# A change to a kernel

A Trainium2 kernel in raw Bass. Each change is traced through the code before it is run; then its result is given, and at the end why.

## The inputs

From the reference program:

~~~python
D_MODEL = 1024
BATCH = 1
SEQ = 256
DEPTH = 2
GRID_W = 64
CTX_LEN = 256
EPS = 1e-6
N_HEADS = 8
HEAD_DIM = 64
V_DIM = 2 * HEAD_DIM
QK_W = N_HEADS * 2 * HEAD_DIM
ATTN_W = N_HEADS * V_DIM
ROPE_HALF = HEAD_DIM // 2
ROPE_BASE = 10000.0
Q_BLOCK = 128
POOL_SIZES = (2, 4, 8, 16)
N_POOL_GROUPS = 4
POOL_W = D_MODEL
POOL_G = POOL_W // N_POOL_GROUPS
CONV_W = D_MODEL
CONV_K = 3
N_BRANCH = 3
N_MOD = 6
N_KEYS = 128
N_EXPERTS = N_KEYS * N_KEYS
PEER_HEADS = 8
PEER_TOPK = 16
PEER_QDIM = 256
PEER_HALF = PEER_QDIM // 2
PEER_CHUNK = 128
Q_OFF = 0
K_OFF = Q_OFF + QK_W
V_OFF = K_OFF + QK_W
POOL_OFF = V_OFF + ATTN_W
CIN_OFF = POOL_OFF + POOL_W
CB_OFF = CIN_OFF + CONV_W
CC_OFF = CB_OFF + CONV_W
GATE_OFF = CC_OFF + CONV_W
IN_W = GATE_OFF + N_BRANCH * D_MODEL
PLE_DIM = 256
MIX_WIDTH = D_MODEL
RET_HEAD_DIM = 128
RET_HEADS = (MIX_WIDTH // 2) // RET_HEAD_DIM
RET_WIDTH = RET_HEADS * RET_HEAD_DIM
MOBA_HEAD_DIM = 128
MOBA_WIDTH = MOBA_HEADS * MOBA_HEAD_DIM
def setup_inputs(seed=0):
    out = dict(first_inputs(seed))
    for name, value in second_inputs(seed + 1).items():
        if name != "x":
            out[name + "_2"] = value
    return out
def setup_inputs(seed=0):
    import zlib
    import numpy as np
    out = dict(_drawn_inputs(seed))
    spreads = {}
    factors = {'q_norm_g': 5.734,
     'k_norm_g': 5.631,
     'lam_vecs': 2.861,
     'attn_norm_g': 4.069,
     'pool_scale': 3.441,
     'norm_g_2': 2.954,
     'ret_norm_g_2': 6.261,
     'q_norm_g_2': 8.0,
     'k_norm_g_2': 8.0,
     'ple_norm_g_2': 15.82}
    for name, (base, spread) in spreads.items():
        noise = np.random.default_rng([zlib.crc32(name.encode()), seed]).standard_normal(out[name].shape)
        drawn = base * np.exp(spread * noise) if base else spread * noise
        out[name] = __import__('jax').numpy.asarray(drawn.astype(out[name].dtype))
    for name, factor in factors.items():
        out[name] = (out[name] * factor).astype(out[name].dtype)
    return out
~~~

## The kernel

This version passes the check below. Parts that the changes do not touch are left out, as marked.

~~~python
import math
from contextlib import ExitStack
import numpy as np
import concourse.bass as bass
from concourse import mybir
F32 = mybir.dt.float32
U32 = mybir.dt.uint32
ALU = mybir.AluOpType
ACT = mybir.ActivationFunctionType
AX_X = mybir.AxisListType.X
P = 128
BANK = 512
D = 1024
KC = D // P
SEQ = 256
NT = 2
N_HEADS, HEAD_DIM = 8, 64
GRID_W = 64
EPS = 1e-6
# ... lines 20 to 22 left out
PEER_HEADS, TOPK = 8, 16
# ... lines 24 to 27 left out
RET_HEADS = 4
# ... lines 29 to 35 left out
        assert key not in self.found, key
# ... lines 37 to 42 left out
    def inc(self, ins, *key):
        self.n += self.step
        ins.then_inc(self.sem, self.step)
        if key:
            self.counts.put(key, self.n)
        return self.n
# ... lines 49 to 52 left out
        self.last = 0
    def beside(self):
        return Lane(self.name, self.e, self.ops, self.passed)
    def inc(self, ins, *key):
        self.last = self.ops.inc(ins, *key)
# ... lines 58 to 61 left out
    def wait_ge(self, of, *key):
        signal = of.ops if isinstance(of, Lane) else of
        self.until(signal, signal.counts.at(key))
# ... lines 65 to 69 left out
    def mark(self, *key):
        self.ops.counts.put(key, max(self.ops.n, 1))
# ... lines 72 to 76 left out
        for first, last, program in sides:
# ... lines 78 to 86 left out
class Kernel:
# ... lines 88 to 95 left out
        self.sp = Lane("sp", nc.sync, signal("sp_ops", 1))
        self.engines = (self.pe, self.act, self.dve, self.pool)
        self.w_in = [signal(f"weights_landed{s}", 16) for s in range(2)]
        self.row_in = [signal(f"row_landed{s}", 16) for s in range(6)]
        self.start_in = signal("start_landed", 16)
        self.c_in = signal("c_landed", 16)
        self.bmod_in = signal("b_mod_landed", 16)
# ... lines 103 to 108 left out
        self.tables_in = signal("tables_landed", 16)
        self.p_in = signal("p_landed", 16)
        self.stored = signal("stored", 16)
        self.mods_out = [signal(f"mods_stored{g}", 16) for g in range(3)]
# ... lines 113 to 121 left out
        self.xT = sb("xT", KC, BANK)
        self.w = [sb(f"w{s}", KC * BANK) for s in range(2)]
        self.big = sb("big", 4, 4 * D)
        self.merged = sb("merged", 4, D)
        self.bb = sb("bb", 16 * 256)
        self.bc = sb("bc", 6, D)
        self.tmp = sb("tmp", 4, BANK)
        self.ident = sb("ident", P)
        self.rope = sb("rope", 2, 4, 32)
        self.small = sb("small", 640)
        self.tmp2 = sb("tmp2", 4, BANK)
        self.mrow = sb("mrow", BANK)
        self.smallu = sb("smallu", 96, dt=U32)
        self.ps = ctx.enter_context(nc.psum_tensor("ps", [P, 8, BANK], F32))
# ... lines 136 to 138 left out
        self.mcol = self.small[:, 320:384]
# ... lines 140 to 143 left out
    def end(self, lane, stage):
        lane.mark("end", stage, lane.name)
    def after(self, lane, stage):
        for e in self.engines:
            lane.wait_ge(e, "end", stage, e.name)
    def load_w(self, sp, s, parts, release, *key):
        if self.w_release[s]:
            sp.wait_ge(self.pe, *self.w_release[s])
        for dst, src in parts[:-1]:
            self.w_in[s].inc(sp.e.dma_start(dst, src))
        self.w_in[s].inc(sp.e.dma_start(*parts[-1]), "w", *key)
        self.w_release[s] = release
    def wk(self, s, kc=KC):
        return self.w[s][:, 0:kc * BANK].rearrange("p (k n) -> p k n", k=kc)
    def load_row(self, sp, i, row, *key):
        n = row.shape[-1]
        self.row_in[i].inc(sp.e.dma_start(self.bc[:, i, 0:n], row.broadcast_to((P, n))), "row", *key)
    def linear_sp(self, sp, name, chunks, source, kc=KC, last=0):
        for c in range(chunks):
            self.load_w(sp, c % 2, [(self.wk(c % 2, kc), source(c))], (name, "mm", c, last), name, c)
    def linear_pe(self, pe, name, lhs, tiles, chunks, out, kc=KC, rows=P, flip=0):
        nb = len(tiles)
        for c in range(chunks):
            s = c % 2
            pe.wait_ge(self.w_in[s], "w", name, c)
            for i, tile in enumerate(tiles):
                b = (c + flip) % 2 * nb + i
                if c > 1:
                    pe.wait_ge(out, name, "out", c - 2, i)
                for k in range(kc):
                    ins = pe.e.matmul(self.ps[0:rows, b, :], lhs(k, tile), self.wk(s, kc)[:, k, :], start=k == 0, stop=k == kc - 1)
                pe.inc(ins, name, "mm", c, i)
    def transposed_pe(self, pe, name, src, n_tiles, banks=8):
        for tile in range(n_tiles):
            for half in range(2):
                i = 2 * tile + half
                if i >= banks:
                    pe.wait_ge(self.act, name, "turned", i - banks)
# ... lines 182 to 185 left out
    def transposed_act(self, act, name, n_tiles, dst, banks=8):
        for i in range(2 * n_tiles):
            act.wait_ge(self.pe, name, "turn", i)
            tile, k0 = i // 2, 4 * (i % 2)
            act.inc(act.e.copy(dst[:, k0:k0 + 4, tile * P:(tile + 1) * P],
                               self.ps[:, i % banks, :].rearrange("p (k t) -> p k t", k=4)), name, "turned", i)
    def norm_sp(self, sp, name, slots, g_row, mods):
        self.load_row(sp, slots[0], g_row, name, 0)
        if mods is not None:
            self.load_row(sp, slots[1], mods(1), name, 1)
            self.load_row(sp, slots[2], mods(0), name, 2)
    def norm_act(self, act, name, tiles):
        junk = self.tmp[:, 0:2, :].rearrange("p a b -> p (a b)")
# ... lines 199 to 201 left out
    def norm_pool(self, pool, name, n, col=8):
        s = self.small[:, col:col + n]
        pool.wait_ge(self.dve, name, "mean")
        pool.inc(pool.e.tensor_tensor(s, s, self.minus_half.broadcast_to((P, n)), ALU.pow), name, "rstd")
    def norm_dve(self, dve, name, tiles, dst, slots, modulated):
        n = len(tiles)
        gain = None
        if slots is not None:
            gain, shift = self.bc[:, slots[0], :], self.bc[:, slots[2], :]
            dve.wait_ge(self.row_in[slots[0]], "row", name, 0)
        if modulated:
            dve.wait_ge(self.row_in[slots[1]], "row", name, 1)
            dve.wait_ge(self.row_in[slots[2]], "row", name, 2)
            dve.inc(dve.x.scalar_tensor_tensor(out=gain, in0=self.bc[:, slots[1], :], scalar=1.0, in1=gain, op0=ALU.add, op1=ALU.mult))
        s = self.small[:, 8:8 + n]
        dve.wait_ge(self.act, name, "squares")
        dve.inc(dve.x.tensor_scalar(s, s, 1.0 / D, EPS, ALU.mult, ALU.add), name, "mean")
        dve.wait_ge(self.pool, name, "rstd")
        for i, tile in enumerate(tiles):
            rstd = self.small[:, 8 + i:9 + i]
            if gain is None:
                dve.inc(dve.x.tensor_scalar(dst(i), self.h[:, tile, :], rstd, None, ALU.mult))
                continue
            dve.inc(dve.x.scalar_tensor_tensor(out=dst(i), in0=self.h[:, tile, :], scalar=rstd, in1=gain, op0=ALU.mult, op1=ALU.mult))
            if modulated:
                dve.inc(dve.x.tensor_tensor(dst(i), dst(i), shift, ALU.add))
        dve.mark(name, "normed")
# ... lines 229 to 236 left out
    def start_pool(self, pool):
        pool.inc(pool.e.iota(self.smallu[:, 64:80], pattern=[[1, TOPK]], base=0, channel_multiplier=0), "iota")
# ... lines 239 to 254 stand in the diff
    def mods_stored(self, sp, l, rows):
# ... lines 256 to 293 stand in the diff
        dve.wait_ge(self.bmod_in, "b_mod")
        dve.wait_ge(self.act, "mod column", l, 3)
        dve.inc(dve.x.scalar_tensor_tensor(out=scale, in0=scale, scalar=1.0, in1=gain, op0=ALU.add, op1=ALU.mult), "mod gain", l)
    def rstd_dve(self, dve, name, tiles, dst):
        n = len(tiles)
        s = self.small[:, 8:8 + n]
        dve.wait_ge(self.act, name, "squares")
        dve.inc(dve.x.tensor_scalar(s, s, 1.0 / D, EPS, ALU.mult, ALU.add), name, "mean")
        dve.wait_ge(self.pool, name, "rstd")
# ... lines 303 to 311 left out
    def modulated(self, lane, name, l, streams, dst):
        for k in range(lane is self.dve, KC, 2):
            lane.wait_ge(self.pe, name, "turn", k)
            lane.wait_ge(self.dve, "mod gain", l)
            for i, s in enumerate(streams):
                at = 32 * l + 2 * k + s
                shift, gain = self.mcol[:, at:at + 1], self.mcol[:, at + 16:at + 17]
# ... lines 319 to 330 left out
    def mod_dve(self, dve):
        cT, sg = self.small[:, 32:48], self.small[:, 64:80]
        dve.wait_ge(self.act, "c tanh")
# ... lines 334 to 339 left out
    def norm_rope_dve(self, dve, l, tile, scratch):
        g, ss = self.small[:, 128:256], self.small[:, 256:288]
        sq = scratch[:, :, :].rearrange("p a (s d) -> p (a s) d", d=64)
        qk = self.big[:, tile, 0:2 * D].rearrange("p (s d) -> p s d", d=64)
        qk4 = self.big[:, tile, 0:2 * D].rearrange("p (a s d) -> p a s d", a=2, d=64)
        dve.wait_ge(self.gain_in, "qk gain", l)
# ... lines 346 to 348 left out
        dve.wait_ge(self.pool, "rope", l, tile, "rstd")
# ... lines 350 to 353 left out
    def k_norm_dve(self, dve, l, tile, scratch):
        ss = self.small[:, 256:272]
        sq = scratch[:, 0:2, :].rearrange("p a (s d) -> p (a s) d", d=64)
# ... lines 357 to 360 left out
        dve.wait_ge(self.pool, "rope", l, tile, "rstd")
# ... lines 362 to 368 left out
    def norm_rope_pool(self, pool, l, tile):
        n = 32 if tile < 2 else 16
        ss = self.small[:, 256:256 + n]
        pool.wait_ge(self.dve, "rope", l, tile, "mean")
# ... lines 373 to 386 left out
    def columns(self, name, l, c):
        return self.d[name][l, c].rearrange("p (k n) -> p k n", n=BANK)
# ... lines 389 to 392 left out
    def project_act(self, act, name, tiles, first, chunks, flip=0):
# ... lines 394 to 502 left out
    def gated_dve(self, dve, l, branch, tiles, product, first, scale_row=None, beside=None):
# ... lines 504 to 528 left out
        tiles = list(range(2 * streams))
# ... lines 530 to 543 left out
        tiles = list(range(2 * streams))
# ... lines 545 to 576 left out
        bank = lambda n: 2 * ((n + 2) % 4)
        for pair in range(N_HEADS // 2):
# ... lines 579 to 630 left out
        bank = lambda n: 2 * ((n + 2) % 4)
        scale = HEAD_DIM ** -0.5
# ... lines 633 to 635 left out
        for pair in range(N_HEADS // 2):
# ... lines 637 to 672 left out
        bank = lambda n: 2 * ((n + 2) % 4)
        scale = HEAD_DIM ** -0.5
# ... lines 675 to 684 left out
        for pair in range(N_HEADS // 2):
# ... lines 686 to 713 left out
        sq = self.tmp[:, 0:2, :].rearrange("p a (s d) -> p (a s) d", d=P)
        ss = self.small[:, 256:264]
# ... lines 716 to 720 left out
            dve.inc(dve.x.tensor_scalar(ss, ss, 1.0 / P, EPS, ALU.mult, ALU.add), "att norm", l, tile, "mean")
            dve.wait_ge(self.pool, "att norm", l, tile, "rstd")
# ... lines 723 to 725 left out
        ss = self.small[:, 256:264]
        for tile in range(2):
            pool.wait_ge(self.dve, "att norm", l, tile, "mean")
            pool.inc(pool.e.tensor_tensor(ss, ss, self.minus_half.broadcast_to((P, 8)), ALU.pow), "att norm", l, tile, "rstd")
# ... lines 730 to 804 left out
        pe.wait_ge(self.act, f"mT{l}", "turned", 2 * len(tiles) - 1)
# ... lines 806 to 986 left out
        for turn in range(KC):
# ... lines 988 to 994 left out
        xT, place = self.aheadT(), self.ahead_place()
        proj_w, conv_w = self.ahead_w()
        for turn in range(KC):
# ... lines 998 to 1019 left out
        for turn in range(KC):
# ... lines 1021 to 1043 left out
        for turn in range(KC):
# ... lines 1045 to 1059 left out
        plan, at, n = {"emptied": []}, first, 0
# ... lines 1061 to 1067 left out
        at, length, _ = self.plans[name][stage]
# ... lines 1069 to 1072 left out
        use = self.plans[name][stage][2] + n
# ... lines 1074 to 1080 left out
    def side_linear_sp(self, sp, name, stage, chunks, source, slots=(0, 1)):
# ... lines 1082 to 1084 left out
    def side_linear_pe(self, pe, name, stage, chunks, lhs, slots=(0, 1), first=0, n_all=None):
# ... lines 1086 to 1098 left out
    def side_copied_act(self, act, name, stage, chunks, dst, n_all=None):
# ... lines 1100 to 1115 left out
    def side_gated_pe(self, pe, name, stage, product, lhs, turned, ready=None):
# ... lines 1117 to 1165 left out
    def side_gated_dve(self, dve, name, stage, product, sg, merged, src, first, scale_row=None):
# ... lines 1167 to 1246 left out
        tmp = self.tmp[:, :, :].rearrange("p a b -> p (a b)")
        w1 = self.w[1]
        turned = lambda a: a.rearrange("p (k t) -> p k t", k=KC)
# ... lines 1250 to 1360 left out
        pool.inc(pool.e.tensor_tensor(v["ss"], v["ss"], self.minus_half.broadcast_to((P, 32)), ALU.pow), name, "q rstd")
        yield self.slot(name, "gate0", 0.02, 10)
        pool.wait_ge(self.dve, name, "o mean")
        pool.inc(pool.e.tensor_tensor(v["ss"][:, 0:16], v["ss"][:, 0:16], self.minus_half.broadcast_to((P, 16)), ALU.pow), name, "o rstd")
# ... lines 1365 to 1367 left out
        sq = v["sg"][0].rearrange("p (s d) -> p s d", d=64)
# ... lines 1369 to 1374 left out
        dve.inc(dve.x.tensor_scalar(v["ss"], v["ss"], 1.0 / 64, EPS, ALU.mult, ALU.add), name, "q mean")
# ... lines 1376 to 1379 left out
            dve.inc(dve.x.tensor_tensor(q(n), q(n), v["ss"][:, 8 * n:8 * n + 8].unsqueeze(2).broadcast_to((P, 8, 64)), ALU.mult))
            dve.inc(dve.x.tensor_tensor(q(n), q(n), v["gain"].unsqueeze(1).broadcast_to((P, 8, 64)), ALU.mult))
# ... lines 1382 to 1386 left out
        cols = lambda head: slice(head * P, (head + 1) * P)
# ... lines 1388 to 1433 left out
        bank = lambda u: self.side_bank(name, "att", 3 * (u // 2) + 1 + u % 2)
# ... lines 1435 to 1462 left out
        scale, lam = HEAD_DIM ** -0.5, self.small[:, 80:84]
# ... lines 1464 to 1478 left out
        sq, ss = v["sg"][0].rearrange("p (s d) -> p s d", d=P), v["ss"]
# ... lines 1480 to 1576 left out
        for at, (kind, e) in enumerate(self.peer_order()):
# ... lines 1578 to 1611 left out
        for at, (kind, e) in enumerate(self.peer_order()):
# ... lines 1613 to 1633 left out
        tile, cols = step // PEER_HEADS, slice(step % PEER_HEADS * TOPK, step % PEER_HEADS * TOPK + TOPK)
# ... lines 1635 to 1659 left out
        row = p["row"]
# ... lines 1661 to 1675 left out
        dve.inc(dve.x.scalar_tensor_tensor(out=g2, in0=g2, scalar=1.0, in1=x, op0=ALU.add, op1=ALU.mult), name, "weights", part)
# ... lines 1677 to 1685 left out
    def summed_dve(self, dve, name, p, tile, h):
        t = self.merged[:, tile, :]
        dve.wait_ge(self.row_in[0], "row", name, "gate")
# ... lines 1689 to 1696 left out
    def peer_dve(self, dve, l, stream, ahead=False):
        name, p = f"peer{l}{stream}", self.peer_views()
        dve.wait_ge(self.pe, f"{name} xT", "turn", 3)
# ... lines 1700 to 1705 left out
        for at, (kind, e) in enumerate(self.peer_order()):
# ... lines 1707 to 1715 left out
            if k == 0:
                if step % 2:
                    dve.wait_ge(self.pe, name, "experts turned", part)
# ... lines 1719 to 1727 left out
            row = p["ring"][:, slot, :]
            dve.inc(dve.e.tensor_tensor_reduce(out=row, in0=row, in1=p["xc"], scale=1.0, scalar=0.0, op0=ALU.mult, op1=ALU.add,
                                               accum_out=p["hid"][tile][:, e % P:e % P + 1]), name, "dot", e)
# ... lines 1731 to 1740 left out
        for at, (kind, e) in enumerate(order):
# ... lines 1742 to 1760 left out
    def bias_sp(self, sp):
# ... lines 1762 to 1767 left out
        sp.wait_ge(self.stored, "line stored")
        turned = self.merged[:, 2:4, :]
# ... lines 1770 to 1773 left out
    def bias_pe(self, pe):
        self.after(pe, "mixed1")
        pe.wait_ge(self.tables_in, "buckets")
        pe.inc(pe.e.matmul(self.ps[0:4, 0, :], self.small[0:N_BUCKETS, 32:36], self.tmp[0:N_BUCKETS, 2, :], start=True, stop=True), "line mm")
        pe.wait_ge(self.dve, "line")
    def bias_dve(self, dve):
        dve.wait_ge(self.pe, "line mm")
        dve.inc(dve.x.tensor_copy(self.tmp[0:4, 3, :], self.ps[0:4, 0, :]), "line")
        dve.wait_ge(self.stored, "line stored")
    def second_views(self):
# ... lines 1784 to 1790 stand in the diff
        for qt in range(2):
            for a in range(2):
                pe.inc(pe.e.matmul(self.ps[:, 2 * qt + a, :], self.small[:, 512:640], self.merged[:, 2 + qt, a * BANK:(a + 1) * BANK],
                                   start=True, stop=True), "bias mm", qt, a)
    def second_setup_act(self, act):
        self.after(act, "peer10")
        b4 = self.bias.rearrange("p (h q k) -> p h q k", h=4, q=2)
        for qt in range(2):
            for a in range(2):
                act.wait_ge(self.pe, "bias mm", qt, a)
# ... lines 1801 to 1806 left out
                                          pattern=[[0, 4], [-1, SEQ]], channel_multiplier=1), "masked", qt)
    def in2_cols(self, c):
# ... lines 1809 to 1845 stand in the diff
        self.linear_pe(pe, f"out2{i}", self.lhs, [0, 1], 2, self.dve)
        pe.wait_ge(self.dve, f"norm ple{i}", "normed")
# ... lines 1848 to 1878 stand in the diff
        for c in range(2):
            for t in range(2):
# ... lines 1881 to 1904 stand in the diff
        dve.wait_ge(self.tables_in, "tables 2")
        dve.wait_ge(self.act, f"in2{i}", "out", 3, 1)
        for t in range(2):
            self.rotate_dve(dve, self.big[:, t, 0:D].rearrange("p (s d) -> p s d", d=P), self.rot2[:, 0, t, :], self.rot2[:, 1, t, :], 8, 64, sc)
            qk = self.big[:, t, 2 * D:3 * D].rearrange("p (s d) -> p s d", d=P)
            dve.inc(dve.x.tensor_tensor(sc, qk, qk, ALU.mult))
            dve.inc(dve.x.reduce_sum(ss, sc, AX_X))
            dve.inc(dve.x.tensor_scalar(ss, ss, 1.0 / P, EPS, ALU.mult, ALU.add), "qk 2", i, t, "mean")
            dve.wait_ge(self.pool, "qk 2", i, t, "rstd")
            dve.inc(dve.x.tensor_tensor(qk, qk, ss.unsqueeze(2).broadcast_to((P, 8, P)), ALU.mult))
# ... lines 1915 to 1964 stand in the diff
        pool.inc(pool.e.tensor_tensor(s, s, self.minus_half.broadcast_to((P, n)), ALU.pow), *key, "rstd")
    def second_pool(self, pool, i):
        ss = self.small[:, 384:392]
# ... lines 1968 to 2001 stand in the diff
                pe.wait_ge(self.act, *key, "turned", s, 1)
                if pair:
                    pe.wait_ge(self.dve, "heads", i, pair - 1, "a", s)
# ... lines 2005 to 2008 left out
            for s in range(2):
                B = 4 * s
# ... lines 2011 to 2017 left out
                for n, terms in enumerate(([0], [0, 1])):
                    for m in terms:
                        first = pair * 256 + D + s * P
# ... lines 2021 to 2023 left out
                for n, terms in enumerate(([0], [0, 1])):
                    for m in terms:
                        first = pair * 256 + 3 * D + s * P
# ... lines 2027 to 2029 left out
    def heads2_act(self, act, i):
        for pair in range(RET_HEADS // 2):
            key = ("heads", i, pair)
            for s in range(2):
                T = self.w[s][:, 1024:2048].rearrange("p (b n) -> p b n", b=2)
# ... lines 2035 to 2040 stand in the diff
                act.wait_ge(self.dve, *key, "max", s)
                for q in range(2):
                    act.inc(act.e.activation(sm3[:, q, :], sm3[:, q, :], ACT.Exp, bias=mx[:, q:q + 1], accum_out=mx[:, 2 + q:3 + q]))
                act.mark(*key, "exp", s)
            for s in range(2):
                B = 4 * s
                act.wait_ge(self.pe, *key, "a turn", s)
                act.inc(act.e.copy(self.w[s][:, 3072:3456], self.ps[:, B, 0:384]), *key, "aT", s)
                act.wait_ge(self.pe, *key, "pv", s)
                for half in range(2):
# ... lines 2051 to 2056 stand in the diff
            for s in range(2):
                B, cols = 4 * s, slice(pair * 1024 + s * 512, pair * 1024 + (s + 1) * 512)
                sT, sm = self.w[s][:, 2048:2560], self.w[s][:, 2560:3072]
                mx = self.small[:, 400 + 8 * s:408 + 8 * s]
                dve.wait_ge(self.pe, *key, "scores", s)
                if pair:
                    dve.wait_ge(self.pe, "heads", i, pair - 1, "pv", s)
# ... lines 2064 to 2070 left out
            for s in range(2):
                sm3 = self.w[s][:, 2560:3072].rearrange("p (q k) -> p q k", q=2)
                mx = self.small[:, 400 + 8 * s:408 + 8 * s]
# ... lines 2074 to 2079 stand in the diff
        self.mods_sp(sp, 0, (2, 3))
        self.layer0_sp(sp)
        self.mods_sp(sp, 1, (2, 3))
# ... lines 2083 to 2092 left out
        sp.wait_ge(self.dve, "end", "second1", "dve")
        self.stored.inc(sp.e.dma_start(self.d["out"].rearrange("b (t p) d -> p (b t) d", p=P), self.h[:, 0:2, :]), "out")
        sp.wait_ge(self.stored, "out")
# ... lines 2096 to 2102 stand in the diff
        self.ahead_prep_pe(pe)
        self.after(pe, "ahead ready")
        together(self.peer_pe(pe, 0, 1), [(0, 512, self.ahead_pe(pe.beside()))])
# ... lines 2106 to 2114 left out
    def program_act(self):
        act = self.act
        self.mod_act(act)
# ... lines 2118 to 2124 stand in the diff
        self.after(act, "ahead ready")
        self.norm_act(act, "norm201", [2, 3])
# ... lines 2127 to 2130 left out
        act.wait_ge(self.stored, "line stored")
# ... lines 2132 to 2160 left out
    def program_pool(self):
        pool = self.pool
        self.start_pool(pool)
        pool.wait_ge(self.dve, "c silu")
# ... lines 2165 to 2191 left out
def tables():
# ... lines 2193 to 2230 left out
        L, k, cols = w.shape
# ... lines 2232 to 2249 left out
def program(nc, arrays, known):
    dram = {n: nc.dram_tensor(f"in_{n}", a.shape, mybir.dt.from_np(a.dtype), kind="ExternalInput").ap() for n, a in arrays.items()}
    dram["mods"] = nc.dram_tensor("mods", (2, 2, 6 * D), F32).ap()
    dram["ahead"] = nc.dram_tensor("ahead", (NT, P, 4 * D), F32).ap()
    dram["ahead_conv"] = nc.dram_tensor("ahead_conv", (KC, P, SEQ), F32).ap()
    dram["line"] = nc.dram_tensor("line", (4, BANK), F32).ap()
    dram["out"] = nc.dram_tensor("out_0", (1, SEQ, D), F32, kind="ExternalOutput").ap()
# ... lines 2257 to 2270 left out
~~~

## The check

Each version is built for the chip and then run in the instruction-level simulator with its race detector on. The run must end, and the outputs must be finite and agree with the reference within bounds. A version can fail by a data race, a semaphore race, a deadlock, NaN or inf, wrong values, a read of memory that it has not written, or a refusal by the build. The simulator fills memory that was never written with NaN and refuses most reads of bytes that still belong to an earlier tile.

## Change 1, to the kernel above

~~~diff
--- before.py
+++ after.py
@@ -239,16 +239,17 @@
     def start_dve(self, dve):
         dve.inc(dve.e.memset(self.minus_half, -0.5))
         dve.inc(dve.e.memset(self.root_2_pi, ROOT))
+        dve.inc(dve.e.memset(self.ps[:, 6:8, 0:P], 0.0))
         dve.wait_ge(self.pool, "iota")
         dve.inc(dve.e.tensor_copy(self.iota, self.smallu[:, 64:80]))
     def mod_place(self, l, c):
         g = (12 * l + c) % 3
-        return g, slice(32 + 32 * g, 34 + 32 * g)
+        return g, slice((1 + g) * P, (2 + g) * P)
     def mods_start_sp(self, sp):
         self.c_in.inc(sp.e.dma_start(self.small[:, 32:48].rearrange("p (k s) -> p k s", s=2), self.d["c_cols"]), "c")
         self.bmod_in.inc(sp.e.dma_start(self.ident[:, :], self.d["ident"]))
         self.bmod_in.inc(sp.e.dma_start(self.small[:, 416:432], self.d["norm1_cols"]))
-        self.bmod_in.inc(sp.e.dma_start(self.mrow[0:24, :], self.d["b_mod"].rearrange("l (c n) -> (l c) n", n=BANK)), "b_mod")
+        self.bmod_in.inc(sp.e.dma_start(self.mrow[0:96, 0:P], self.d["b_mod"].rearrange("l (c n) -> (l c) n", n=P)), "b_mod")
     def mods_sp(self, sp, l, chunks):
         for c in chunks:
             self.load_w(sp, c % 2, [(self.wk(c % 2), self.columns("w_mod", l, c))], ("mod", l, c), "mod", l, c)
@@ -256,38 +257,53 @@
         for r in rows:
             for c in (2 * r, 2 * r + 1):
                 sp.wait_ge(self.mods_out[self.mod_place(l, c)[0]], "mods", l, c)
-    def mods_pe(self, pe, l, chunks, bank=7):
+    def mods_pe(self, pe, l, chunks, turn=2):
         cT = self.small[:, 32:48]
+        def turned(c):
+            pe.wait_ge(self.act, "mod copied", 12 * l + c)
+            if c:
+                pe.wait_ge(self.act, "mod column", l, c - 1)
+            for g in range(4):
+                at = slice(32 * g, 32 * g + 2)
+                ins = pe.e.matmul(self.ps[:, turn, 2 * g:2 * g + 2], self.mrow[at, self.mod_place(l, c)[1]], self.ident[at, at],
+                                  start=True, stop=True)
+            pe.inc(ins, "mod turned", l, c)
         for c in chunks:
-            n, (g, at) = 12 * l + c, self.mod_place(l, c)
+            n, w = 12 * l + c, self.wk(c % 2)
             pe.wait_ge(self.w_in[c % 2], "w", "mod", l, c)
-            if n >= 3:
-                pe.wait_ge(self.act, "mod copied", n - 3)
+            if n >= 2:
+                pe.wait_ge(self.act, "mod copied", n - 2)
             for k in range(KC):
-                pe.e.matmul(self.ps[at, bank, :], cT[:, 2 * k:2 * k + 2], self.wk(c % 2)[:, k, :], start=k == 0, stop=False)
-            ins = pe.e.matmul(self.ps[at, bank, :], self.ident[0:24, n:n + 1].broadcast_to((24, 2)), self.mrow[0:24, :], start=False, stop=True)
+                for g in range(4):
+                    pe.e.matmul(self.ps[32 * g:32 * g + 2, 6 + n % 2, 0:P], cT[:, 2 * k:2 * k + 2], w[:, k, g * P:(g + 1) * P],
+                                start=k == 0, stop=False)
+            for g in range(4):
+                m = 4 * n + g
+                ins = pe.e.matmul(self.ps[32 * g:32 * g + 2, 6 + n % 2, 0:P], self.ident[0:96, m:m + 1].broadcast_to((96, 2)),
+                                  self.mrow[0:96, 0:P], start=False, stop=True)
             pe.inc(ins, "mod", l, c)
-            if c < 4:
-                pe.wait_ge(self.act, "mod copied", n)
-                if c:
-                    pe.wait_ge(self.act, "mod column", l, c - 1)
-                for j in range(4):
-                    ins = pe.e.matmul(self.ps[:, 6, 2 * j:2 * j + 2], self.mrow[at, j * P:(j + 1) * P], self.ident[at, at], start=True, stop=True)
-                pe.inc(ins, "mod turned", l, c)
-    def mods_act(self, act, l, chunks, bank=7):
+            if c - 1 in chunks and c - 1 < 4:
+                turned(c - 1)
+        if chunks[-1] < 4:
+            turned(chunks[-1])
+    def mods_act(self, act, l, chunks, turn=2):
         for c in chunks:
             n, (g, at) = 12 * l + c, self.mod_place(l, c)
             act.wait_ge(self.pe, "mod", l, c)
             if n >= 3:
-                act.wait_ge(self.mods_out[g], "mods", (n - 3) // 12, (n - 3) % 12)
                 if (n - 3) % 12 < 4:
                     act.wait_ge(self.pe, "mod turned", (n - 3) // 12, (n - 3) % 12)
-            act.inc(act.e.copy(self.mrow[at, :], self.ps[at, bank, :]), "mod copied", n)
-            act.wait_ge(act, "mod copied", n)
-            self.mods_out[g].inc(act.e.dma_start(self.d["mods"][l][:, c * BANK:(c + 1) * BANK], self.mrow[at, :]), "mods", l, c)
+                else:
+                    act.wait_ge(self.mods_out[g], "mods", (n - 3) // 12, (n - 3) % 12)
+            act.inc(act.e.copy(self.mrow[0:98, at], self.ps[0:98, 6 + n % 2, 0:P]), "mod copied", n)
             if c < 4:
                 act.wait_ge(self.pe, "mod turned", l, c)
-                act.inc(act.e.copy(self.mcol[:, 32 * l + 8 * c:32 * l + 8 * c + 8], self.ps[:, 6, 0:8]), "mod column", l, c)
+                act.inc(act.e.copy(self.mcol[:, 32 * l + 8 * c:32 * l + 8 * c + 8], self.ps[:, turn, 0:8]), "mod column", l, c)
+                continue
+            act.wait_ge(act, "mod copied", n)
+            for i in range(4):
+                stored = act.e.dma_start(self.d["mods"][l][:, c * BANK + i * P:c * BANK + (i + 1) * P], self.mrow[32 * i:32 * i + 2, at])
+                self.mods_out[g].inc(stored, *(("mods", l, c) if i == 3 else ()))
     def mod_columns_dve(self, dve, l):
         scale = self.mcol[:, 32 * l + 16:32 * l + 32].rearrange("p (k s) -> p k s", s=2)
         gain = self.small[:, 416 + 8 * l:424 + 8 * l].unsqueeze(2).broadcast_to((P, KC, 2))
@@ -1784,7 +1800,9 @@
         self.decay = self.big[:, 2, 0:2048]
         self.bias = self.big[:, 2, 2048:4096]
         self.rot2 = self.big[:, 3, 0:256].rearrange("p (a t d) -> p a t d", a=2, t=2)
-        self.pT = self.big[:, 3, 256:768].rearrange("p (k n) -> p k n", k=2)
+        self.pT = [self.big[:, 3, 256 + 512 * i:768 + 512 * i].rearrange("p (k n) -> p k n", k=2) for i in range(2)]
+        self.ple_w = [[self.bb[:, 2048 * i + 1024 * c:2048 * i + 1024 * (c + 1)].rearrange("p (k n) -> p k n", k=2) for c in range(2)]
+                      for i in range(2)]
     def second_setup_pe(self, pe):
         self.after(pe, "peer10")
         pe.wait_ge(self.tables_in, "flip")
@@ -1809,37 +1827,50 @@
         part, turn, s = c // 4, (c % 4) // 2, c % 2
         first = turn * 2048 + part * 1024 + s * BANK
         return slice(first, first + BANK)
+    def in2_sp(self, sp, i, chunks):
+        for c in chunks:
+            self.load_w(sp, c % 2, [(self.wk(c % 2), self.columns("w_in_2", i, self.in2_cols(c).start // BANK))], (f"in2{i}", "mm", c, 1), f"in2{i}", c)
     def second_sp(self, sp, i):
-        d = self.d
-        self.after(sp, "peer10" if i == 0 else "second0")
-        self.norm_sp(sp, f"norm2nd{i}", (0, 1, 2), d["norm_g_2"][i:i + 1, :], None)
-        g = self.small[:, 128:384]
+        d, g = self.d, self.small[:, 128:384]
+        self.in2_sp(sp, i, range(2))
+        if i == 0:
+            self.after(sp, "peer10")
+            for n in range(2):
+                self.load_row(sp, n, d["norm_g_2"][n:n + 1, :], f"norm2nd{n}", 0)
+        else:
+            sp.wait_ge(self.dve, "qk ready", 0)
         self.gain_in.inc(sp.e.dma_start(g[:, 0:P], d["q_norm_g_2"][i:i + 1, :].broadcast_to((P, P))))
         self.gain_in.inc(sp.e.dma_start(g[:, P:2 * P], d["k_norm_g_2"][i:i + 1, :].broadcast_to((P, P))), "qk gain 2", i)
-        self.load_row(sp, 4, d["ret_norm_g_2"][i:i + 1, :], "ret gain", i)
-        self.load_row(sp, 3, d["ple_norm_g_2"][i:i + 1, :], "ple gain", i)
         if i == 0:
-            self.tables_in.inc(sp.e.dma_start(self.decay, d["decay"]))
-            self.tables_in.inc(sp.e.dma_start(self.rot2, d["rot2"]), "tables 2")
-        self.linear_sp(sp, f"in2{i}", 8, lambda c: self.columns("w_in_2", i, self.in2_cols(c).start // BANK), last=1)
-        self.p_in.inc(sp.e.dma_start(self.pT, d["pT"][i].rearrange("(k p) n -> p k n", p=P)), "p", i)
-        self.after(sp, f"heads{i}")
+            self.tables_in.inc(sp.e.dma_start(self.rot2, d["rot2"]))
+            self.tables_in.inc(sp.e.dma_start(self.decay, d["decay"]), "tables 2")
+            for n in range(2):
+                self.load_row(sp, 4 + n, d["ret_norm_g_2"][n:n + 1, :], "ret gain", n)
+                self.load_row(sp, 3 - n, d["ple_norm_g_2"][n:n + 1, :], "ple gain", n)
+                self.p_in.inc(sp.e.dma_start(self.pT[n], d["pT"][n].rearrange("(k p) n -> p k n", p=P)))
+                for c in range(2):
+                    ins = sp.e.dma_start(self.ple_w[n][c], self.columns("w_ple_2", n, c))
+                    if n and c:
+                        self.p_in.inc(ins, "p")
+                    else:
+                        self.p_in.inc(ins)
+        self.in2_sp(sp, i, range(2, 8))
+        sp.wait_ge(self.pe, "heads", i, 1, "pv", 1)
         self.residual_sp(sp, f"out2{i}", "w_out_2", i, 1)
         self.linear_sp(sp, f"gate2{i}", 2, lambda c: self.columns("w_ple_gate_2", i, c), last=1)
-        self.linear_sp(sp, f"ple2{i}", 2, lambda c: self.columns("w_ple_2", i, c), kc=2, last=1)
     def second_pe(self, pe, i):
         mixed = lambda t: self.merged[:, t, :]
         if i:
-            self.after(pe, "second0")
+            pe.wait_ge(self.act, "gate20", "out", 1, 1)
         pe.wait_ge(self.dve, f"norm2nd{i}", "normed")
         self.transposed_pe(pe, f"x2T{i}", mixed, 2)
         pe.wait_ge(self.act, f"x2T{i}", "turned", 3)
         self.linear_pe(pe, f"in2{i}", self.lhs, [0, 1], 8, self.act)
-        self.end(pe, f"in2{i}")
-        self.after(pe, f"in2{i}")
+        pe.wait_ge(self.dve, "qk ready", i)
+        pe.wait_ge(self.act, f"in2{i}", "out", 7, 1)
         self.heads2_pe(pe, i)
-        self.end(pe, f"heads{i}")
-        self.after(pe, f"heads{i}")
+        self.ple_pe(pe, i)
+        pe.wait_ge(self.act, "ple out", i, 1, 1)
         pe.wait_ge(self.dve, "mixed 2", i)
         self.transposed_pe(pe, f"m2T{i}", mixed, 2)
         pe.wait_ge(self.act, f"m2T{i}", "turned", 3)
@@ -1848,31 +1879,38 @@
         self.transposed_pe(pe, f"g2T{i}", mixed, 2)
         pe.wait_ge(self.act, f"g2T{i}", "turned", 3)
         self.linear_pe(pe, f"gate2{i}", self.lhs, [0, 1], 2, self.act)
-        pe.wait_ge(self.act, f"gate2{i}", "out", 1, 1)
-        pe.wait_ge(self.p_in, "p", i)
-        self.linear_pe(pe, f"ple2{i}", lambda k, t: self.pT[:, k, t * P:(t + 1) * P], [0, 1], 2, self.act, kc=2)
-        self.end(pe, f"second{i}")
+    def ple_bank(self, c, t):
+        return 4 * c + 2 + t
+    def ple_pe(self, pe, i):
+        pe.wait_ge(self.p_in, "p")
+        for c in range(2):
+            for t in range(2):
+                for k in range(2):
+                    ins = pe.e.matmul(self.ps[:, self.ple_bank(c, t), :], self.pT[i][:, k, t * P:(t + 1) * P], self.ple_w[i][c][:, k, :],
+                                      start=k == 0, stop=k == 1)
+                pe.inc(ins, "ple", i, c, t)
     def second_act(self, act, i):
         if i:
-            self.after(act, "second0")
+            act.wait_ge(self.dve, "second h", 0)
         self.norm_act(act, f"norm2nd{i}", [0, 1])
         self.transposed_act(act, f"x2T{i}", 2, self.xT)
         for c in range(8):
             for t in range(2):
                 act.wait_ge(self.pe, f"in2{i}", "mm", c, t)
                 act.inc(act.e.copy(self.big[:, t, self.in2_cols(c)], self.ps[:, (c % 2) * 2 + t, :]), f"in2{i}", "out", c, t)
+        act.wait_ge(self.dve, "qk ready", i)
         for t in range(2):
-            act.wait_ge(self.dve, "silu free", i, t)
-            act.inc(act.x.activation(self.tmp[:, 2:4, :], self.z2(t), ACT.Tanh, scale=0.5), "silu tanh", i, t)
-        self.end(act, f"in2{i}")
-        self.after(act, f"in2{i}")
+            act.inc(act.x.activation(self.silu2(t), self.z2(t), ACT.Tanh, scale=0.5), "silu tanh", i, t)
         self.heads2_act(act, i)
-        self.end(act, f"heads{i}")
-        self.after(act, f"heads{i}")
+        for c in range(2):
+            for t in range(2):
+                act.wait_ge(self.pe, "ple", i, c, t)
+                act.inc(act.e.copy(self.merged[:, 2 + t, c * BANK:(c + 1) * BANK], self.ps[:, self.ple_bank(c, t), :]), "ple out", i, c, t)
+        self.transposed_act(act, f"m2T{i}", 2, self.xT)
+        junk = self.tmp[:, 0:2, :].rearrange("p a b -> p (a b)")
         for t in range(2):
-            act.wait_ge(self.dve, "centred", i, t)
-            act.inc(act.e.activation(self.tmp[:, t, :], self.merged[:, t, 0:BANK], ACT.Square), "centred squares", i, t)
-        self.transposed_act(act, f"m2T{i}", 2, self.xT)
+            act.inc(act.x.activation(junk, self.merged[:, 2 + t, :], ACT.Square, accum_out=self.small[:, 10 + t:11 + t]))
+        act.mark("ple squares", i)
         act.wait_ge(self.dve, f"out2{i}", "out", 1, 1)
         self.norm_act(act, f"norm ple{i}", [0, 1])
         self.transposed_act(act, f"g2T{i}", 2, self.xT)
@@ -1881,24 +1919,15 @@
                 act.wait_ge(self.pe, f"gate2{i}", "mm", c, t)
                 act.inc(act.e.activation(self.big[:, t, c * BANK:(c + 1) * BANK], self.ps[:, c * 2 + t, :], ACT.Tanh, scale=0.5),
                         f"gate2{i}", "out", c, t)
-        for c in range(2):
-            for t in range(2):
-                act.wait_ge(self.pe, f"ple2{i}", "mm", c, t)
-                act.inc(act.e.copy(self.big[:, t, D + c * BANK:D + (c + 1) * BANK], self.ps[:, c * 2 + t, :]), f"ple2{i}", "out", c, t)
-        junk = self.tmp[:, 0:2, :].rearrange("p a b -> p (a b)")
-        for t in range(2):
-            act.inc(act.x.activation(junk, self.big[:, t, D:2 * D], ACT.Square, accum_out=self.small[:, 8 + t:9 + t]))
-        act.mark("ple squares", i)
-        self.end(act, f"second{i}")
+    def silu2(self, t):
+        return self.tmp[:, 2 - 2 * t:4 - 2 * t, :]
     def z2(self, t):
         return self.big[:, t, 0:4 * D].rearrange("p (a b n) -> p a b n", a=2, b=4)[:, :, 3, :]
     def second_dve(self, dve, i):
-        if i:
-            self.after(dve, "second0")
-        else:
+        if not i:
             self.after(dve, "peer10")
         mixed = lambda t: self.merged[:, t, :]
-        self.norm_dve(dve, f"norm2nd{i}", [0, 1], mixed, (0, 1, 2), False)
+        self.norm_dve(dve, f"norm2nd{i}", [0, 1], mixed, (i, None, None), False)
         g, ss = self.small[:, 128:384], self.small[:, 384:392]
         sc = self.tmp[:, 0:2, :].rearrange("p a (s d) -> p (a s) d", d=P)
         dve.wait_ge(self.gain_in, "qk gain 2", i)
@@ -1915,50 +1944,36 @@
             qk4 = self.big[:, t, 2 * D:3 * D].rearrange("p (a s d) -> p a s d", a=2, d=P)
             gg = g.rearrange("p (a d) -> p a d", a=2).unsqueeze(2).broadcast_to((P, 2, 4, P))
             dve.inc(dve.x.tensor_tensor(qk4, qk4, gg, ALU.mult))
+        dve.mark("qk ready", i)
+        dve.wait_ge(self.row_in[4 + i], "row", "ret gain", i)
         for t in range(2):
-            dve.mark("silu free", i, t)
-            sg = self.tmp[:, 2:4, :]
+            sg, z = self.silu2(t), self.z2(t)
             dve.wait_ge(self.act, "silu tanh", i, t)
             dve.inc(dve.x.tensor_scalar(sg, sg, 0.5, 0.5, ALU.mult, ALU.add))
-            dve.inc(dve.x.tensor_tensor(self.z2(t), self.z2(t), sg, ALU.mult))
-        self.end(dve, f"in2{i}")
-        self.after(dve, f"in2{i}")
+            dve.inc(dve.x.tensor_tensor(z, z, sg, ALU.mult))
+            dve.inc(dve.x.tensor_tensor(z[:, 0, :], z[:, 0, :], self.bc[:, 4 + i, 0:BANK], ALU.mult))
         self.heads2_dve(dve, i)
-        self.end(dve, f"heads{i}")
-        self.after(dve, f"heads{i}")
-        x = [self.merged[:, t, 0:BANK].rearrange("p (s d) -> p s d", d=P) for t in range(2)]
-        mean = [self.small[:, 392 + 4 * t:396 + 4 * t] for t in range(2)]
-        sq = [self.tmp[:, t, :].rearrange("p (s d) -> p s d", d=P) for t in range(2)]
-        dve.wait_ge(self.row_in[4], "row", "ret gain", i)
+        dve.mark("mixed 2", i)
+        e, s = self.merged[:, 2:4, :], self.small[:, 10:12]
+        dve.wait_ge(self.row_in[3 - i], "row", "ple gain", i)
+        dve.wait_ge(self.act, "ple squares", i)
+        dve.inc(dve.x.tensor_scalar(s, s, 1.0 / D, EPS, ALU.mult, ALU.add), "ple norm", i, "mean")
+        dve.wait_ge(self.pool, "ple norm", i, "rstd")
         for t in range(2):
-            dve.inc(dve.x.reduce_sum(mean[t], x[t], AX_X))
-            dve.inc(dve.x.tensor_scalar(mean[t], mean[t], 1.0 / P, None, ALU.mult))
-            dve.inc(dve.x.tensor_tensor(x[t], x[t], mean[t].unsqueeze(2).broadcast_to((P, 4, P)), ALU.subtract), "centred", i, t)
-            dve.wait_ge(self.act, "centred squares", i, t)
-            dve.inc(dve.x.reduce_sum(ss[:, 4 * t:4 * t + 4], sq[t], AX_X))
-        dve.inc(dve.x.tensor_scalar(ss, ss, 1.0 / P, EPS, ALU.mult, ALU.add), "ret norm", i, "mean")
-        dve.wait_ge(self.pool, "ret norm", i, "rstd")
-        for t in range(2):
-            dve.inc(dve.x.tensor_tensor(x[t], x[t], ss[:, 4 * t:4 * t + 4].unsqueeze(2).broadcast_to((P, 4, P)), ALU.mult))
-            dve.inc(dve.x.tensor_tensor(self.merged[:, t, 0:BANK], self.merged[:, t, 0:BANK], self.bc[:, 4, 0:BANK], ALU.mult))
-            m = self.merged[:, t, :].rearrange("p (a n) -> p a n", a=2)
-            dve.inc(dve.x.tensor_tensor(m, m, self.z2(t), ALU.mult))
-        dve.mark("mixed 2", i)
+            dve.inc(dve.x.scalar_tensor_tensor(out=e[:, t, :], in0=e[:, t, :], scalar=self.small[:, 10 + t:11 + t], in1=self.bc[:, 3 - i, :],
+                                               op0=ALU.mult, op1=ALU.mult))
         self.residual_dve(dve, f"out2{i}", [0, 1], None)
         dve.wait_ge(self.pe, f"m2T{i}", "turn", 3)
         self.norm_dve(dve, f"norm ple{i}", [0, 1], mixed, None, False)
-        gate, e = self.big[:, 0:2, 0:D], self.big[:, 0:2, D:2 * D]
-        dve.wait_ge(self.row_in[3], "row", "ple gain", i)
-        s = self.small[:, 8:10]
-        dve.wait_ge(self.act, "ple squares", i)
-        dve.inc(dve.x.tensor_scalar(s, s, 1.0 / D, EPS, ALU.mult, ALU.add), "ple norm", i, "mean")
-        dve.inc(dve.x.tensor_scalar(gate, gate, 0.5, 0.5, ALU.mult, ALU.add))
-        dve.wait_ge(self.pool, "ple norm", i, "rstd")
-        for t in range(2):
-            dve.inc(dve.x.scalar_tensor_tensor(out=e[:, t, :], in0=e[:, t, :], scalar=self.small[:, 8 + t:9 + t], in1=self.bc[:, 3, :],
-                                               op0=ALU.mult, op1=ALU.mult))
-            dve.inc(dve.x.tensor_tensor(e[:, t, :], e[:, t, :], gate[:, t, :], ALU.mult))
-            dve.inc(dve.x.tensor_tensor(self.h[:, t, :], self.h[:, t, :], e[:, t, :], ALU.add))
+        for c in range(2):
+            cols = slice(c * BANK, (c + 1) * BANK)
+            for t in range(2):
+                gate, hh = self.big[:, t, cols], self.h[:, t, cols]
+                dve.wait_ge(self.act, f"gate2{i}", "out", c, t)
+                dve.inc(dve.x.tensor_scalar(gate, gate, 0.5, 0.5, ALU.mult, ALU.add))
+                dve.inc(dve.x.tensor_tensor(gate, gate, e[:, t, cols], ALU.mult))
+                dve.inc(dve.x.tensor_tensor(hh, hh, gate, ALU.add))
+        dve.mark("second h", i)
         self.end(dve, f"second{i}")
     def power_pool(self, pool, s, n, *key):
         pool.wait_ge(self.dve, *key, "mean")
@@ -1968,34 +1983,21 @@
         self.norm_pool(pool, f"norm2nd{i}", 2)
         for t in range(2):
             self.power_pool(pool, ss, 8, "qk 2", i, t)
-        self.end(pool, f"in2{i}")
-        self.after(pool, f"in2{i}")
-        self.heads2_pool(pool, i)
-        self.end(pool, f"heads{i}")
-        self.power_pool(pool, ss, 8, "ret norm", i)
+        for pair in range(2):
+            self.power_pool(pool, ss[:, 4 * pair:4 * pair + 4], 4, "ret norm", i, pair)
+        self.power_pool(pool, self.small[:, 10:12], 2, "ple norm", i)
         self.norm_pool(pool, f"norm ple{i}", 2)
-        self.power_pool(pool, self.small[:, 8:10], 2, "ple norm", i)
         self.end(pool, f"second{i}")
-    def heads2_pool(self, pool, i):
-        for pair in range(RET_HEADS // 2):
-            for s in range(2):
-                if pair:
-                    pool.wait_ge(self.pe, "heads", i, pair - 1, "turn", s, 1)
-                st = self.w[s][:, 0:1024].rearrange("p (a t d) -> p a t d", a=4, t=2)
-                for a, off in enumerate((0, BANK, 2 * D, 2 * D + BANK)):
-                    first = off + pair * 256 + s * P
-                    pool.inc(pool.e.tensor_copy(st[:, a, :, :], self.big[:, 0:2, first:first + P]), "heads", i, pair, "staged", s, a)
     def heads2_pe(self, pe, i):
         for pair in range(RET_HEADS // 2):
             key = ("heads", i, pair)
             for s in range(2):
-                st = self.w[s][:, 0:1024].rearrange("p (a d) -> p a d", a=8)
-                pe.wait_ge(self.pool, *key, "staged", s, 3)
                 if pair:
                     pe.wait_ge(self.act, "heads", i, pair - 1, "o", s, 1)
                 for b in range(2):
                     for j in range(4):
-                        ins = pe.e.transpose(self.ps[:, 4 * s + b, j * P:(j + 1) * P], st[:, 4 * b + j, :], self.ident[:, :])
+                        first = 2 * D * b + BANK * (j // 2) + pair * 256 + s * P
+                        ins = pe.e.transpose(self.ps[:, 4 * s + b, j * P:(j + 1) * P], self.big[:, j % 2, first:first + P], self.ident[:, :])
                     pe.inc(ins, *key, "turn", s, b)
             for s in range(2):
                 T = self.w[s][:, 1024:2048].rearrange("p (b n) -> p b n", b=2)
@@ -2035,6 +2037,8 @@
                 for b in range(2):
                     act.wait_ge(self.pe, *key, "turn", s, b)
                     act.inc(act.e.copy(T[:, b, :], self.ps[:, 4 * s + b, :]), *key, "turned", s, b)
+            if pair:
+                self.ret_squares_act(act, i, 0)
             for s in range(2):
                 sm3 = self.w[s][:, 2560:3072].rearrange("p (q k) -> p q k", q=2)
                 mx = self.small[:, 400 + 8 * s:408 + 8 * s]
@@ -2051,6 +2055,11 @@
                     first = half * BANK + pair * 256 + s * P
                     act.inc(act.e.copy(self.merged[:, 0:2, first:first + P],
                                        self.ps[:, B + 1, half * 256:(half + 1) * 256].rearrange("p (n d) -> p n d", n=2)), *key, "o", s, half)
+        self.ret_squares_act(act, i, 1)
+    def ret_squares_act(self, act, i, pair):
+        act.wait_ge(self.dve, "heads", i, pair, "centred")
+        act.inc(act.e.activation(self.tmp[:, pair, :].rearrange("p (t n) -> p t n", t=2), self.merged[:, 0:2, pair * 256:(pair + 1) * 256],
+                                 ACT.Square), "heads", i, pair, "squares")
     def heads2_dve(self, dve, i):
         for pair in range(RET_HEADS // 2):
             key = ("heads", i, pair)
@@ -2074,6 +2083,41 @@
                 dve.wait_ge(self.act, *key, "exp", s)
                 dve.inc(dve.x.reciprocal(mx[:, 4:6], mx[:, 2:4]))
                 dve.inc(dve.x.tensor_tensor(sm3, sm3, mx[:, 4:6].unsqueeze(2).broadcast_to((P, 2, 256)), ALU.mult), *key, "a", s)
+            if pair:
+                self.ret_scaled_dve(dve, i, 0)
+                self.moba_gated_dve(dve, i, 0)
+            self.ret_centred_dve(dve, i, pair)
+            if pair:
+                self.moba_gated_dve(dve, i, 1)
+            self.ret_squares_dve(dve, i, pair)
+        self.ret_scaled_dve(dve, i, 1)
+    def ret_pair(self, pair):
+        return self.merged[:, 0:2, pair * 256:(pair + 1) * 256].rearrange("p t (s d) -> p t s d", d=P)
+    def ret_centred_dve(self, dve, i, pair):
+        x = self.ret_pair(pair)
+        mean = self.small[:, 392 + 4 * pair:396 + 4 * pair].rearrange("p (t s) -> p t s", t=2)
+        dve.wait_ge(self.act, "heads", i, pair, "o", 1, 1)
+        dve.inc(dve.x.reduce_sum(mean, x, AX_X))
+        dve.inc(dve.x.tensor_scalar(mean, mean, 1.0 / P, None, ALU.mult))
+        dve.inc(dve.x.tensor_tensor(x, x, mean.unsqueeze(3).broadcast_to((P, 2, 2, P)), ALU.subtract), "heads", i, pair, "centred")
+    def ret_squares_dve(self, dve, i, pair):
+        ss = self.small[:, 384 + 4 * pair:388 + 4 * pair]
+        dve.wait_ge(self.act, "heads", i, pair, "squares")
+        dve.inc(dve.x.reduce_sum(ss, self.tmp[:, pair, :].rearrange("p (a d) -> p a d", d=P), AX_X))
+        dve.inc(dve.x.tensor_scalar(ss, ss, 1.0 / P, EPS, ALU.mult, ALU.add), "ret norm", i, pair, "mean")
+    def ret_scaled_dve(self, dve, i, pair):
+        dve.wait_ge(self.pool, "ret norm", i, pair, "rstd")
+        for t in range(2):
+            for s in range(2):
+                first, n = pair * 256 + s * P, 384 + 4 * pair + 2 * t + s
+                x = self.merged[:, t, first:first + P]
+                dve.inc(dve.x.scalar_tensor_tensor(out=x, in0=x, scalar=self.small[:, n:n + 1], in1=self.z2(t)[:, 0, first:first + P],
+                                                   op0=ALU.mult, op1=ALU.mult))
+    def moba_gated_dve(self, dve, i, pair):
+        dve.wait_ge(self.act, "heads", i, pair, "o", 1, 1)
+        for t in range(2):
+            x = self.merged[:, t, BANK + pair * 256:BANK + (pair + 1) * 256]
+            dve.inc(dve.x.tensor_tensor(x, x, self.z2(t)[:, 1, pair * 256:(pair + 1) * 256], ALU.mult))
     def program_sp(self):
         sp = self.sp
         self.start_sp(sp)
@@ -2096,7 +2140,7 @@
     def program_pe(self):
         pe = self.pe
         self.layer0_pe(pe)
-        self.mods_pe(pe, 1, (2, 3))
+        self.mods_pe(pe, 1, (2, 3), 5)
         self.after(pe, "mixed0")
         together(self.peer_pe(pe, 0, 0), [(0, 1, self.ctx_pe(pe.beside()))])
         self.end(pe, "peer00")
@@ -2118,7 +2162,7 @@
         self.layer0_act(act)
         self.after(act, "mixed0")
         self.norm_act(act, "norm200", [0, 1])
-        self.mods_act(act, 1, (2, 3))
+        self.mods_act(act, 1, (2, 3), 5)
         together(self.peer_act(act, 0, 0), [(0, 1, self.ctx_act(act.beside()))])
         self.end(act, "peer00")
         self.ahead_prep_act(act)
~~~

### Trace

1. Hunks in order.
- `start_dve`: zeroes `ps[:, 6:8, 0:P]`. `mod_place` now gives columns of `mrow`. `b_mod` lands as 96 rows of 128.
- `mods_pe`/`mods_act`: banks 6 and 7 alternate, four column groups, turn bank 2 or 5. Only chunks c>=4 are stored, by four DMAs each.
- `second_views`: two `pT` in `big[:, 3, 256:1280]`, four `ple_w` in `bb`.
- `second_sp`: two early `w` loads; `bc` rows 0-5 hold both layers' gains; one `p_in` key.
- `second_pe`, `second_act`, `second_dve`, `second_pool`: stage barriers become single waits; the ple product moves ahead of `m2T`, in banks 2, 3, 6, 7; `merged[:, 2:4]` and `small[:, 10:12]` are used.
- `heads2_*`: Pool staging is removed, and the retention norm runs per pair.
- Programs: turn bank 5 for layer 1's chunks (2, 3).

2. Bias shape. `b_mod` is 2 x 6144, so n=128 gives 96 rows. Row `m = 4 * n + g` with n=12l+c reaches 4*23+3=95. The selector `ident[0:96, m:m+1]` picks that row from `mrow[0:96, 0:P]`. Places are columns 128:256, 256:384 and 384:512, so they never touch the bias columns.

3. Is `ps[0:98, 6 + n % 2, 0:P]` fully written? Matmuls write partitions 32g and 32g+1. The rest come from the memset of all 128 partitions, columns 0:128, in both banks. PE reads cT, which DVE computes after `start_dve`. PE's wait for it lies in left-out lines, as it did before. DVE's count passes the memset first. ACT reads after `"mod"`, so the order carries over.

4. Do four groups in one bank spoil each other's accumulation? The PSUM page of the Trainium skill gives a zero region of bank x quadrant. Outputs at partitions 0, 32, 64 and 96 lie in different quadrants, so each `start=k == 0` clears only its own bits.

5. Trips for chunks (0,1): c=0 goes to bank 6, c=1 to bank 7, then `turned(0)` waits for copied 0. ACT copies 0, waits turned 0, writes column 0, then copies 1. `turned(1)` waits for copied 1 and column 0. For (2,3), n=14 waits copied 12; c=2 has c-1=1 outside the tuple; c=3 runs `turned(2)`, and the end runs `turned(3)`. No cycle appears.
A late chunk, n=12, takes g=0 and waits for the store of (0,9), which exists because 9>=4. Each store adds four times 16, and the key sits on the last. The next user of that semaphore first waits for it, so increments do not mix.

6. The four `turned` matmuls use row groups 0, 32, 64 and 96 and write the same bank and quadrants. Could that be a conflict? The TensorE and PSUM pages of the Trainium skill say matmuls on different row groups overlap, and that different row tiles writing one bank must be kept apart. Their columns differ (`2 * g:2 * g + 2`), but the rule is by bank x quadrant. Nothing stands between the four, so this is a real hazard on silicon. Whether the simulator models overlap between two instructions of the one PE queue is not printed. It stays open as a risk.

7. Bank use around the mods. After layer 1's last `turned(3)`, PE has waited for copied 15, so banks 6 and 7 have been read. The bank 5 column copy is not waited on by PE. A two-tile peer transpose through `transposed_pe` would use banks 0-3, and later PE work waiting for ACT's turned copies would follow that column copy in ACT's order. Peer, ctx and layer 0 bank choices are left out, so bank 2 there and bank 6 for c>=4 cannot be closed.

8. `norm_dve(..., (i, None, None), False)` evaluates `self.bc[:, slots[2], :]` with None. The language example indexes `small_input[None, :]`, so None is an accepted index, and `shift` is unused when not modulated. The row wait is `"row", "norm2nd{i}", 0` on `row_in[i]`, which `load_row(sp, n, ..., f"norm2nd{n}", 0)` meets. Ret gain uses slots 4 and 5, ple gain 3 and 2. The waits match.

9. Early `in2_sp(sp, i, range(2))`. For i=1, `w_release` holds gate20's mm keys, and PE's heads work precedes them. For i=0 the load no longer waits for `"peer10"`. If the peer stage used `w` as scratch without `w_release`, this would race, but those views are left out. After the heads, `sp.wait_ge(self.pe, "heads", i, 1, "pv", 1)` follows every use of `w[s]`: aT and T are consumed by PE at or before pv.

10. Direct transposes. The old staged index 4b+j meant a=2b+j//2 and tile j%2, with offsets 0, 512, 2D and 2D+512. The new `first = 2 * D * b + BANK * (j // 2) + ...` equals these. PE waits for `"qk ready"` and in2 out 7,1, so q, k and v are final. DVE's z columns 1536:2048 and 3584:4096 are disjoint from what PE reads.

11. Pair schedule. DVE at pair 0 waits for act squares 0, which ACT issues in pair 1 after PE's turns. Those need only act `"o"` of pair 0 and the earlier a marks. ACT's exp of pair 1 comes after squares 0, and DVE's max of pair 1 comes after `ret_squares_dve` 0. Pool order (ret 0, ret 1, ple norm, norm ple) matches DVE's order. No deadlock.

12. `tmp` reuse. `silu2(1)` is `tmp[:, 0:2]`, consumed by DVE before heads; `"centred"` then orders ACT's squares. The ple junk in `tmp[:, 0:2]` follows `transposed_act` of m2T, whose turn needs `"mixed 2"`, after DVE's reads of both pairs.
Statistics order is [t,s] in the mean, in `ss` and in `n = 384 + 4 * pair + 2 * t + s`. The gain is folded into `z[:, 0, :]`, which gives the same product.

13. Ple. `"p"` is keyed on the sixth DMA, so all have landed. Scores feed softmax before pv, and heads' ACT copies of banks 0, 1, 4 and 5 precede the ple copies in ACT's order. PE waits `"ple out", i, 1, 1` before m2T takes banks 0-3. `merged[:, 2:4]` for i=1 is rewritten after `"second h", 0`, which follows the last read of e. `bb` needs 4096 columns and has 16*256.

14. Between layers, `small[:, 8:10]`, h and `big` are released by `"second h"`. xT and banks 0-3 are released by gate20 out 1,1. The removed end marks of PE and ACT have no printed waiter left: the store waits only for DVE's end of `second1`.

15. Forecast: no printed line shows a certain fault. The riskiest new access is ACT's 98-partition read of banks 6 and 7, closed by the memset plus `pe.wait_ge(self.act, "mod copied", n - 2)`. Remaining risks include the shared turn bank across row tiles and the early `w` loads against hidden peer buffers; either would show as a race. A pass is more likely.

Verdict before the run: it passes the check (chance of passing: 66 in 100).

### Result

The version failed with a data race.

~~~text
PsumBankConflict: PSUM bank conflict (core 0): PE WRITE(ps) and the earlier PE WRITE(ps) both use PSUM bank 2, partitions 0-31, and nothing orders them: the earlier instruction is PE instruction #73 and engine PE is only synchronized with PE instructions through #36. PSUM collision: two Tensor Engine matmuls from different row tiles (stationary operands at SBUF partitions 0 and 32, tiling mode 32x128) write the same PSUM bank quadrant (partitions 0-127 and 0-127) without ordering. The PE array runs different row tiles of one tiling mode concurrently; on trn2 this is NRT error 1004 (PSUM_COLLISION) at 4 or more fp32 columns per matmul and silently wrong sums at 1-2 columns.
Prior Instruction I-515 :  PE Matmult wait:S[act_ops]>=6 out=[dt.float32@ps_set+1024:[[4096, 128], [1, 2]]] in=[dt.float32@ident_set:[[128, 2], [1, 2]], dt.float32@mrow_set+128:[[512, 2], [1, 128]]] start_tensor_calc=True stop_tensor_calc=True tile_size=(32, 128) tile_position=(0, 0) 
Current Instruction I-516 :  PE Matmult out=[dt.float32@ps_set+1026:[[4096, 128], [1, 2]]] in=[dt.float32@ident_set+4128:[[128, 2], [1, 2]], dt.float32@mrow_set+16512:[[512, 2], [1, 128]]] start_tensor_calc=True stop_tensor_calc=True tile_size=(32, 128) tile_position=(32, 0) 
  F
~~~

## Trying a fix

Step 6 found this fault. PE instruction #73 is `turned` with g=0, stationary rows at 0; the next has g=1, rows at 32. Both write bank 2 on partitions 0-127. One repair is to use one row tile: one 98-row matmul picking columns 32g and 32g+1 of `ident`.

~~~diff
--- before.py
+++ after.py
@@ -264,8 +264,7 @@
             if c:
                 pe.wait_ge(self.act, "mod column", l, c - 1)
-            for g in range(4):
-                at = slice(32 * g, 32 * g + 2)
-                ins = pe.e.matmul(self.ps[:, turn, 2 * g:2 * g + 2], self.mrow[at, self.mod_place(l, c)[1]], self.ident[at, at],
-                                  start=True, stop=True)
+            picked = self.ident[0:98, :].rearrange("p (g s) -> p g s", s=32)[:, :, 0:2]
+            ins = pe.e.matmul(self.ps[:, turn, 0:8].rearrange("p (g s) -> p g s", s=2), self.mrow[0:98, self.mod_place(l, c)[1]], picked,
+                              start=True, stop=True)
             pe.inc(ins, "mod turned", l, c)
         for c in chunks:
~~~

One matmul fills the eight columns in the same order, so no second row tile writes the bank. ACT has copied all 98 rows of that place before it. Rows outside the eight meet zeros of `ident`; they hold memset zeros or older bank contents, which must be finite. New risks are the three-dimensional moving operand and those rows. Bank 2 or 6 against hidden work and the early `w` loads stay open, but a pass is likelier. Chance of passing: 75 in 100.

The patched version passed the check.

The run confirms that `turned(c)` with one 98-row matmul passes the check; the patched version was not run on a chip. The patch cures the fault: one row tile now writes the turn bank, and no wait was added. One row tile was not the only possible repair: a separate bank for each row tile, or a completion wait between the writes, would also keep the rule. The patch gives up the four small row-tiled matmuls of the change. The other rows of `mrow` must now hold finite values, since they are multiplied by zeros. No other printed place shows the same slip.

## Why change 1 failed

The rule that decides the case stands in the message and on the PSUM page of the Trainium skill: matmuls from different row tiles of one tiling mode may not write one bank and quadrant unordered. Disjoint columns and the single PE queue do not help. A chip would be harmed too: that page reports silently wrong sums at one or two columns. This kernel on a chip: not run.

Before the change, the four `j` matmuls shared one `at`, hence one row tile.

The trace in hindsight. Step 6 found the pair and stated the rule, then left it open: "Whether the simulator models overlap between two instructions of the one PE queue is not printed." Its fault was to let a doubt about what the simulator models keep it from a verdict on what it had itself called a real hazard on silicon.

Step 15 then called a fault that is certain by the written rule a remaining risk. It named the 98-partition read as the riskiest access, though the patched version keeps that read and passes.

Step 4 was right, because its matmuls differ in column tile and so write different quadrants; their stationary operands also all start at partition 0. Step 6 is the opposite layout.

The early `w` loads that steps 9 and 15 also suspected stand unchanged in the patched version.

To carry over. When a change makes TensorE matmuls use different row tiles of one tiling mode, as when their stationary operands start at partitions 0 and 32, check that unordered ones do not write the same PSUM bank and quadrant. One PE queue and disjoint columns do not protect them.
